# A change to a kernel

A Trainium2 kernel in raw Bass. Each change is traced through the code before it is run; then its result is given, and at the end why.

## The inputs

From the reference program:

~~~python
D_MODEL = 1024
BATCH = 1
SEQ = 256
DEPTH = 2
N_MIXERS = 2
SSM_EXPAND = 2
SSM_D_INNER = SSM_EXPAND * D_MODEL
SSM_HEADDIM = 64
SSM_N_HEADS = SSM_D_INNER // SSM_HEADDIM
SSM_N_GROUPS = 8
SSM_HEADS_PER_GROUP = SSM_N_HEADS // SSM_N_GROUPS
SSM_D_STATE = 128
SSM_CONV_K = 4
SSM_CHUNK = 128
SSM_CONV_DIM = SSM_D_INNER + 2 * SSM_N_GROUPS * SSM_D_STATE
SSM_IN_DIM = SSM_D_INNER + SSM_CONV_DIM + SSM_N_HEADS
ATTN_HEAD_DIM = 64
ATTN_N_HEADS = D_MODEL // (2 * ATTN_HEAD_DIM)
ATTN_V_DIM = 2 * ATTN_HEAD_DIM
ATTN_QKV_DIM = 3 * D_MODEL
ROT_DIM = ATTN_HEAD_DIM // 4
ROPE_THETA = 500000.0
Q_BLOCK = 128
MOE_GROUPS = 4
MOE_EXPERTS_PER_GROUP = 8
MOE_N_EXPERTS = MOE_GROUPS * MOE_EXPERTS_PER_GROUP
MOE_TOP_K = 2
MOE_D_FF = 512
MOE_BLOCK = 128
DEEPNORM_ALPHA = (2 * DEPTH) ** 0.25
DEEPNORM_BETA = (8 * DEPTH) ** -0.25
NORM_EPS = 1e-5
N_SSM_LAYERS = (DEPTH + N_MIXERS - 1) // N_MIXERS
N_ATTN_LAYERS = DEPTH // N_MIXERS
N_META = 16
EXPAND = 2
BLOCK = 128
def setup_inputs(seed=0):
    out = dict(first_inputs(seed))
    for name, value in second_inputs(seed + 1).items():
        if name != "x":
            out[name + "_2"] = value
    return out
def setup_inputs(seed=0):
    import zlib
    import numpy as np
    out = dict(_drawn_inputs(seed))
    spreads = {}
    factors = {'ssm_d': 5.437,
     'ssm_norm_w': 3.256,
     'attn_lam_k2': 3.53,
     'attn_subln_w': 5.825,
     'norm_g_2': 6.636,
     'mla_g_q_lat_2': 8.0,
     'mla_g_kv_lat_2': 8.0,
     'mla_g_qn_2': 8.0,
     'mla_g_kn_2': 8.0,
     'swa_g_qn_2': 8.0,
     'swa_g_kn_2': 8.0,
     'swa_sink_2': 8.0,
     'lru_b_a_2': 64.0,
     'lru_b_x_2': 63.924,
     'lru_conv_b_2': 8.0}
    for name, (base, spread) in spreads.items():
        noise = np.random.default_rng([zlib.crc32(name.encode()), seed]).standard_normal(out[name].shape)
        drawn = base * np.exp(spread * noise) if base else spread * noise
        out[name] = jnp.asarray(drawn.astype(out[name].dtype))
    for name, factor in factors.items():
        out[name] = (out[name] * factor).astype(out[name].dtype)
    return out
~~~

## The kernel

This version passes the check below. Parts that the changes do not touch are left out, as marked.

~~~python
import itertools
import math
from contextlib import ExitStack
import numpy as np
import concourse.bass as bass
from concourse import mybir
ALU = mybir.AluOpType
ACT = mybir.ActivationFunctionType
AXX = mybir.AxisListType.X
F32 = mybir.dt.float32
BF16 = mybir.dt.bfloat16
I32 = mybir.dt.int32
U32 = mybir.dt.uint32
U16 = mybir.dt.uint16
NSLOT = 7
# ... lines 16 to 38 left out
class Sig:
    def __init__(self, sem, keys, after=None):
        self.sem, self.keys, self.raised, self.after = sem, list(keys), 0, after
        at = after.end if after else 0
        self.value = {k: at + i + 1 for i, k in enumerate(self.keys)}
        self.end = at + len(self.keys)
    def __call__(self, *key):
        return self.sem, self.value[key]
    def up(self, *key):
        assert self.keys[self.raised] == key, (self.keys[self.raised], key)
        assert not self.after or self.after.raised == len(self.after.keys)
        self.raised += 1
        return self.sem, 1
class Steps:
    def __init__(self, sem):
        self.sem, self.n = sem, 0
    def __call__(self):
        return self.sem, self.n
    def up(self):
        self.n += 1
        return self.sem, 1
class Banks:
    def __init__(self, banks):
        self.banks, self.i, self.gone, self.at = list(banks), 0, {}, {}
    def take(self, key, gone):
        b = self.banks[self.i % len(self.banks)]
        self.i += 1
        before, self.gone[id(b)], self.at[key] = self.gone.get(id(b)), gone, b
        return b, before
    def hold(self, key):
# ... lines 69 to 74 stand in the diff
    def __getitem__(self, key):
        return self.at[key]
def each(*ranges):
    return list(itertools.product(*ranges))
def bc(ap, axis, n):
    a = ap.unsqueeze(axis)
    s = list(a.shape)
    s[axis] = n
    return a.broadcast_to(s)
def area(t, at, shape):
    n = int(np.prod(shape))
    ap = t[:, at:at + n]
    if len(shape) == 2:
        ap = ap.rearrange("p (a b) -> p a b", a=shape[0])
    elif len(shape) == 3:
        ap = ap.rearrange("p (a b c) -> p a b c", a=shape[0], b=shape[1])
    elif len(shape) == 4:
        ap = ap.rearrange("p (a b c d) -> p a b c d", a=shape[0], b=shape[1], c=shape[2])
    return ap
class Arena:
    def __init__(self, t, size, at=0):
        self.t, self.size, self.at = t, size, at
    def __call__(self, *shape):
        n = int(np.prod(shape))
        assert self.at + n <= self.size, (self.at, n, self.size)
        a = area(self.t, self.at, shape)
        self.at += n
        return a
def build(nc, A, out):
    ctx = ExitStack()
    with ctx:
# ... lines 106 to 109 left out
        def sig(name, *ranges):
            return Sig(sem(name), each(*ranges))
        def then(before, *ranges):
            return Sig(before.sem, each(*ranges), before)
        ps = [ctx.enter_context(nc.psum_tensor(f"ps{i}", [128, 512], F32)) for i in range(8)]
        ring_t = sb("ring", [128, NSLOT, 4096])
# ... lines 116 to 145 left out
        def kview(k, n, n0=0, w=None):
            return lambda v: v[:, 0:k * n].rearrange("p (k n) -> p k n", k=k)[:, :, n0:n0 + (w or n)]
        def src(w, r0, r1, c0, c1):
            return w[r0:r1, c0:c1].rearrange("(k p) n -> p k n", p=128)
        def project(e, bout, lhs, rhs, ks, start=True, stop=True):
            ks = list(ks)
            for k in ks:
                i = e.matmul(bout, lhs(k), rhs(k), start=start and k == ks[0], stop=stop and k == ks[-1])
            return i
        G8, U8, H8 = range(8), range(8), range(8)
        ident_in = sem("ident_in")
        consts, late, ln_in, small_in, stored = sem("consts"), sem("late"), sem("ln_in"), sem("small_in"), sem("stored")
# ... lines 158 to 161 left out
        turned = Sig(sem("turned"), [(s, t, n) for s in ("x0", "m0", "f0", "m1") for t in range(2) for n in range(2)])
        xT_in = Sig(sem("xT_in"), [k for k in turned.keys if k[0] != "x0" or k[2] == 0])
        ln_var, ln_rs = Sig(sem("ln_var"), NORMS), Sig(sem("ln_rs"), NORMS)
        ln_out = Sig(sem("ln_out"), [k + (i,) for k in NORMS for i in range(2)])
# ... lines 166 to 173 left out
        tr_x, mm_cb, xd_in, Bl_in = sig("tr_x", G8), sig("mm_cb", G8), sig("xd_in", G8), sig("Bl_in", G8)
# ... lines 175 to 179 left out
        mm_y, mm_off, yv_in, off_in = sig("mm_y", G8), sig("mm_off", G8), sig("yv_in", G8), sig("off_in", G8)
# ... lines 181 to 193 left out
        last_mm = Sig(sem("last_mm"), [(l, n, t) for l, t, n in each(L2, range(2), range(2))])
# ... lines 195 to 201 left out
        qkv_mm, qkv_in = Sig(sem("qkv_mm"), QKV), Sig(sem("qkv_in"), QKV)
        roped = sig("roped", range(2), range(2))
        TQK = [(0, 0), (0, 1), (1, 0), (1, 1)]
        qkT_mm = Sig(sem("qkT_mm"), [k + (i,) for k in TQK for i in range(2)])
        qkT_in = Sig(sem("qkT_in"), qkT_mm.keys)
# ... lines 207 to 211 left out
        spl_abs, spl_ln = then(dt_abs, range(1)), then(dt_ln, range(1))
        ZR = [(0, 2), (0, 0), (0, 1), (1, 2), (1, 0), (1, 1)]
        z_sq, z_var, z_rs = Sig(y_sq.sem, ZR, y_sq), Sig(y_var.sem, ZR, y_var), Sig(sem("z_rs"), ZR)
        mz_in, mzT_in = then(ygT_in, range(1)), then(cs_in, range(1))
        mx_in = then(mzT_in, range(1))
        z_in = Sig(y_norm.sem, ZR[1:], y_norm)
        z_mm = Sig(tr_y.sem, [k + (n,) for k in ZR for n in range(2 if k[0] or k[1] < 2 else 1)], tr_y)
        zT_in = Sig(gated.sem, [k + (n,) for k in ZR[1:] for n in range(2)], gated)
        lat_mm = Sig(out_mm.sem, each((2, 0, 1), range(2)), out_mm)
        lat_in, lat_m = then(mz_in, range(2), range(2)), then(off_in, (1, 0))
        kp_in, hm_zero = then(dtA_in, range(1)), then(sl_rs, range(1))
        cleared = then(hm_zero, range(1))
        l_sq, l_var, l_rs, l_in = (sig(n, (2, 0, 1)) for n in ("l_sq", "l_var", "l_rs", "l_in"))
        LT = [(0, 0), (0, 1), (0, 2), (1, 0), (1, 1)]
        lT_mm, lT_in = Sig(sem("lT_mm"), LT), Sig(sem("lT_in"), LT)
        eg_mm, eg_in = then(mm_S, range(16)), then(expa_e, range(16))
        PQ = [(u, t) for u in U8 for t in range(2 if 0 < u < 4 else 3)]
        pq_mm, pk_mm = Sig(mm_y.sem, PQ, mm_y), Sig(mm_off.sem, [k for k in PQ if k[0] < 5], mm_off)
        pq_in = Sig(sem("pq_in"), [(u, t) for u in U8 for t in range(2 if u else 3)])
        pk_in = Sig(sem("pk_in"), [k for k in pq_in.keys if k[0] < 5])
        pq_m, pk_m, kp_u = then(dte_d, range(4, 8)), then(e_sub, (4,)), sig("kp_u", range(4))
        NR = [(0, 0), (1, 0)] + [x for u in range(1, 8) for x in ([(0, u), (1, u)] if u <= 4 else [(0, u)])]
        nr_sq, nr_var, nr_rs, nr_in = (Sig(sem(n), NR) for n in ("nr_sq", "nr_var", "nr_rs", "nr_in"))
        TU = [(i, u, j) for i, u in NR for j in range(3 if u < 4 else 2)]
        tu_mm, tu_in = Sig(sem("tu_mm"), TU), Sig(sem("tu_in"), TU)
        es_mm = Sig(mm_seg.sem, [(u, j, t) for u in U8 for j in range(2) for t in range(2 if j else 3)], mm_seg)
        es_exp = then(nega_e, U8, range(2), range(3))
        es_max, sk_exp, ep_in = sig("es_max", U8, range(2)), sig("sk_exp", range(4, 8), range(2)), sig("ep_in", U8, range(2))
        tp_mm = sig("tp_mm", U8, range(2), range(3))
        tp_a = Sig(sem("tp_a"), [(u, j, k) for u in U8 for j in range(2) for k in ((0, 1, 2) if u < 4 else (0, 2))])
        tp_v = Sig(sem("tp_v"), [(u, j, 1) for u in range(4, 8) for j in range(2)])
        ev_mm, ev_in, mv_in = sig("ev_mm", U8, range(2)), sig("ev_in", U8, range(2)), then(acT_in, range(1, 4))
        EO = [(0, 0, t, i) for t in range(2) for i in range(2)] + [(0, 8, 0, 0), (0, 8, 1, 0), (0, 0, 2, 0)] + [
            (0, 8, 0, 1), (0, 8, 1, 1), (0, 8, 2, 0)] + [
            (1, k, t, 0) for k in (0, 8) for t in ((2, 0, 1) if k else range(3))]
# ... lines 247 to 255 stand in the diff
            def __init__(self):
                self.sems = [sem(f"slot{i}") for i in range(NSLOT)] + [rows_in[0]]
                self.arrived, self.gone, self.chunks = [0] * NSLOT + [16 * 3], [None] * (NSLOT + 1), {}
                self.order = list(range(NSLOT + 1))
            def add(self, key, pieces, gone, slots=NSLOT):
                s = next(x for x in self.order if x < slots)
                self.last(s)
                self.arrived[s] += 16 * pieces
                self.chunks[key] = (s, self.arrived[s], self.gone[s])
                self.gone[s] = gone
            def last(self, s):
                self.order.remove(s)
                self.order.append(s)
            def view(self, *key):
                s = self.chunks[key][0]
                return xl[:, :] if s == NSLOT else ring_t[:, s, :]
            def __call__(self, *key):
                s, n, _ = self.chunks[key]
                return self.sems[s], n
            def before(self, *key):
                return self.chunks[key][2]
        ring = Ring()
        AHEAD = [[("qkv", 0, 0), ("qkv", 0, 1), ("qkv", 0, 2), ("qkv", 1, 2)],
                 [("lat", 0), ("lat", 1), ("eg", 0), ("uq", 0)]]
        for g in range(8):
            ring.add(("w", g), 1, mm_z(g))
            if g % 2 == 0:
                ring.add(("BC", g // 2), 1, mm_conv(g + 1, 1))
        for k0 in (0, 8):
            for n in range(2):
                ring.add(("wo", k0, n), 1, out_mm(k0, 1, n))
# ... lines 287 to 298 left out
        ring.gone[NSLOT - 1] = sc_mm(7, 1)
        for x in (NSLOT - 1, ring.chunks["ao", 0][0], ring.chunks["ao", 1][0]):
            ring.last(x)
        ring_moe(1)
        E = NSLOT - 2
        ring.add(("lat", 0), 1, lat_mm(1, 0), E)
        ring.add(("lat", 1), 1, lat_mm(1, 1), E)
        ring.add(("eg", 0), 1, eg_mm(3), E)
        ring.add(("uq", 0), 1, pq_mm(1, 1), E)
        ring.add(("ukv",), 1, pk_mm(3, 1), E)
        ring.add(("uq", 1), 1, pq_mm(3, 1), E)
        ring.add(("eg", 1), 1, eg_mm(7), E)
        ring.add(("eg", 2), 1, eg_mm(11), E)
        ring.add(("sq", 0), 1, pq_mm(5, 2), E)
        ring.add(("skv",), 1, pk_mm(4, 2), E)
        ring.add(("eg", 3), 1, eg_mm(15), E)
        ring.add(("sq", 1), 1, pq_mm(7, 2), E)
        ring.add(("eo", 0, 0), 1, eo_mm(0, 0, 2, 0), E)
        for n, k0 in ((0, 8), (1, 0), (1, 8)):
            ring.add(("eo", n, k0), 1, eo_mm(n, k0, 1 if n and k0 else 2, 0), E)
        for cb in range(8):
            if cb == 0 or cb == 4:
                if cb == 0:
                    ring.add(("ow", 0), 1, og_mm(0, 1), E)
                ring.add(("lru", cb // 4), 1, lr_mm(cb + 3, 7), E)
            if cb < 7:
                ring.add(("ow", cb + 1), 1, og_mm(cb + 1, 1), E)
        for k0 in (0, 8):
            for n in range(2):
                ring.add(("oo", k0, n), 1, oo_mm(k0, n, 1), E)
        ygT = area(big, 0, (16, 256))
        m = Arena(small, 704)
        dt, dtA, acum, nega, expa, dte = m(2, 32), m(2, 32), m(2, 32), m(32), m(2, 32), m(32)
        t1, t2 = m(2, 32), m(2, 32)
        ssq, rsg = m(4), m(4)
        m = Arena(work, 7680)
        wdt = m(8, 32)
        zs, cv, cs = m(2, 2, 256), m(4, 256), m(2, 4, 256)
        xdt, xD, yv = m(2, 256), m(2, 256), m(2, 256)
        dec = m(2, 4, 128)
        segr, acT = lnb, zs[0:32, 0, 0, :]
        xde, Bl, S0 = m(256), m(128), m(256)
        m = Arena(small, 704)
        st, mv, rs_ = m(2, 2, 6), m(2, 2), m(2)
        m(2)
        gl, el, mk, wg, rk, oh, tmp = m(2, 8), m(2, 32), m(2, 32), m(2, 32), m(2, 32), m(2, 32), m(2, 32)
        gm, mx, mi, fi, s4 = m(2, 4), m(2, 8), m(2, 8), m(2, 8), m(2, 8)
        mxg, fe = m(2, 8), m(2, 8)
        wres, wtmp = m(2, 32), m(2, 32)
        m = Arena(work, 7680)
        S, SW, SWT = m(2, 2, 128), m(2, 2, 128), m(2, 2, 128)
        Sb = m(512).bitcast(BF16).rearrange("p (i t n) -> p i t n", i=2, t=2)
        xgT, sg, hs, hT = m(2, 8, 256), m(512), m(512), m(4, 128)
        rest = xgT[:, 1].rearrange("p k n -> p (k n)").rearrange("p (t n) -> p t n", t=2)
        ys, hb = area(big, 0, (1024,)), big[:, 1024:4096].bitcast(BF16).rearrange("p (i t n) -> p i t n", i=3, t=2)
        mst = small[:, 696:700]
        gx, hx, hTx = area(big, 2048, (512,)), area(big, 2560, (512,)), area(big, 3072, (4, 128))
        m = Arena(small, 704)
        cosT, sinT, ang, a2 = m(2, 8), m(2, 8), m(2, 8), m(2, 8)
        pf, lp, lam = m(2), m(2), m(4)
        mxs, sums, ss = [m(2, 2), m(2, 2)], [m(2, 2), m(2, 2)], m(4, 2)
        u4 = [m(2, 64) for _ in range(4)]
# ... lines 361 to 388 left out
        yT = area(big, 0, (16, 272))
# ... lines 390 to 397 left out
        ii, aa, tt = ([m(2, 2, 272), m(2, 2, 272)] for _ in range(3))
# ... lines 399 to 405 left out
        ab, eb, ob = Banks(ps), Banks(ps), Banks(ps)
# ... lines 407 to 414 left out
        def tensor_in(e, g, part):
            i = g % 2
            wv = kview(8, 512)(ring.view("w", g))
            wb = kview(8, 512)(ring.view("BC", g // 2))
            half, j = part // 2, part % 2
            if half < 2:
# ... lines 421 to 426 left out
                lw = wv[:, :, 256 + 128 * j:384 + 128 * j] if half == 0 else \
                    wb[:, :, 256 * j + 128 * i:256 * j + 128 * i + 128]
                last = project(e, ps[2 + half][:, j * 256:(j + 1) * 256], lambda k: lw[:, k, :],
# ... lines 430 to 432 left out
            else:
                if j == 0:
                    e.wait_ge(*(zs_in(g - 1) if g else ring("w", 0)))
                last = project(e, ps[7][:, j * 256:(j + 1) * 256], lambda k: xT[:, k, j * 128:(j + 1) * 128],
                               lambda k: wv[:, k, 0:256], range(8))
                if j == 1:
                    last.then_inc(*mm_z.up(g))
        def tensor_scan(e, g, part):
            i = g % 2
            BT, CT = cs[:, i, 2, :], cs[:, i, 3, :]
            if part == 0:
                e.wait_ge(*cs_in(g))
                if g:
                    e.wait_ge(*yv_in(g - 1))
# ... lines 447 to 456 left out
                last.then_inc(*mm_cb.up(g))
            elif part == 1:
                if g == 0:
                    for t in range(2):
                        b = ps[4 + t]
                        e.matmul(b[:, :], identb, negU.rearrange("p a b -> p (a b)"), start=True, stop=True)
                        for hh in range(4):
                            last = e.matmul(b[:, hh * 128:(hh + 1) * 128],
                                            dtA[:, t, hh:hh + 1].broadcast_to([128, 128]),
                                            triu, start=False, stop=True, skip_group_check=True)
# ... lines 467 to 472 left out
            elif part == 2:
                e.wait_ge(*dec_in(g))
                for t in range(2):
                    for hh in range(4):
                        last = e.matmul(ps[0][:, t * 256 + hh * 64:t * 256 + hh * 64 + 64], dec[:, t, hh, :],
                                        xdt[:, t, hh * 64:(hh + 1) * 64], start=True, stop=True)
# ... lines 479 to 490 left out
        def tensor_out(e, k0, t, n):
            if t == 0:
                e.wait_ge(*ring("wo", k0, n))
            if k0 == 0 and n == 0:
                e.wait_ge(*ygT_in(6))
            if k0 == 0 and t == 1:
                e.wait_ge(*(zs_in(7) if n == 0 else dec_d(7, 1)))
            if k0 == 8 and t == 0 and n == 0:
                e.wait_ge(*ygT_in(7))
            wv = kview(8, 512)(ring.view("wo", k0, n))
            project(e, oacc[t][n][:, :], lambda k: ygT[:, k, t * 128:(t + 1) * 128], lambda k: wv[:, k - k0, :],
                    range(k0, k0 + 8), start=k0 == 0, stop=k0 == 8).then_inc(*out_mm.up(k0, t, n))
        def tensor_router(e, l, bank, turn, idle):
# ... lines 504 to 506 left out
            for t in range(2):
# ... lines 508 to 520 left out
                for n in range(2):
                    e.wait_ge(*xT_in(s, t, n))
                    last = project(e, bank[t][:, 0:36], lambda k: xT[:, k, t * 128:(t + 1) * 128],
# ... lines 524 to 566 left out
        def tensor_hidden(e, l, p):
# ... lines 568 to 572 left out
            for name, b, done in (("mg", gate_b, gate_mm), ("mu", up_b, up_mm)):
# ... lines 574 to 577 left out
                for a in range(2):
# ... lines 579 to 581 left out
                    w = kview(8, 512)(ring.view(name, l, p, a))
# ... lines 583 to 594 left out
        def tensor_down(e, l, p):
            e.wait_ge(*hT_in(l, p))
            for n in range(2):
                e.wait_ge(*ring("md", l, p, n))
                w = kview(8, 512)(ring.view("md", l, p, n))
# ... lines 600 to 662 left out
        def tensor_crowded(e, l, i, x):
            xp, xd = Sig(x_pe, X_PE), Sig(x_dve, X_DVE)
            wgv, wuv, wdv = (kview(8, 512)(ring_t[:, n, :]) for n in spare[l])
            e.wait_ge(x_dma, 64)
            for t in range(2):
                for b, wv in ((ps[0], wgv), (ps[1], wuv)):
                    last = project(e, b[:, :], lambda k: xT[:, k, t * 128:(t + 1) * 128], lambda k: wv[:, k, :], range(8))
# ... lines 670 to 675 left out
                for n in range(2):
                    project(e, macc[t][n][:, :], lambda f: hTx[:, f, :], lambda f: wdv[:, 4 * n + f, :],
                            range(4), start=False, stop=False).then_inc(*xp.up(t, f"d{n}"))
        def scalar_crowded(e, l, i, x):
            xp, xd, xa = Sig(x_pe, X_PE), Sig(x_dve, X_DVE), Sig(x_act, X_ACT)
# ... lines 681 to 685 left out
        def vector_crowded(e, l, i, x):
            xp, xd, xa = Sig(x_pe, X_PE), Sig(x_dve, X_DVE), Sig(x_act, X_ACT)
# ... lines 688 to 704 left out
        def tensor_qkv(e, hg, w, t, ks=range(8)):
# ... lines 706 to 711 left out
            wv = kview(8, 512)(ring.view("qkv", hg, w))
            last = project(e, ab["qkv", hg, w, t][:, :], lambda k: xT[:, k, t * 128:(t + 1) * 128],
                           lambda k: wv[:, k, :], ks, start=ks[0] == 0, stop=ks[-1] == 7)
# ... lines 715 to 728 left out
        def tensor_scores(e, hd):
            hg, hh = hd // 4, hd % 4
# ... lines 731 to 741 left out
            for q0, k1 in ((0, 128), (128, 256)):
                for c, b in enumerate(bb):
                    pr = slice(64 * c, 64 * c + 64)
                    last = e.matmul(b[:, q0:q0 + k1], qT[hg][pr, hh, q0:q0 + 128], kT[hg][pr, hh, 0:k1], start=False,
                                    stop=True, skip_group_check=True)
# ... lines 747 to 756 left out
        def tensor_values(e, hd):
            hg, hh = hd // 4, hd % 4
# ... lines 759 to 765 left out
            v = vs_[hg][:, :, hh * 128:(hh + 1) * 128]
# ... lines 767 to 782 left out
        def tensor_attn_out(e, half, t, n):
            if half == 0:
                b, gone = ab.hold(("acc", t, n))
# ... lines 786 to 790 left out
            wv = kview(4, 1024)(ring.view("ao", half))[:, :, n * 512:(n + 1) * 512]
            for hp in range(2):
                e.wait_ge(*oT_in(half, hp))
                k = 4 * half + 2 * hp
                last = project(e, b[:, :], lambda k: oT[:, k, t * 128:(t + 1) * 128], lambda k: wv[:, k % 4, :],
# ... lines 796 to 873 left out
        def tensor_gate(e, n):
# ... lines 875 to 879 left out
            j, wv = n % 4, kview(8, 512)(ring.view("eg", n // 4))
            project(e, b[:, 0:272], lambda k: wv[:, k, j * 128:(j + 1) * 128], lambda k: xT[:, k, 0:272],
# ... lines 882 to 895 left out
        def tensor_rows(e, name, u, wv, cols, evict, evict_m, done):
            for t in range(3):
# ... lines 898 to 900 left out
                if t < 2:
                    last = project(e, b[:, 0:cols], lambda k: xT[:, k, t * 128:(t + 1) * 128], wv, range(8))
                else:
                    last = meta_proj(e, b, lambda k: mzT[:, k, :], wv, range(8), cols)
                last.then_inc(*done.up(u, t))
        def tensor_proj_q(e, u):
            if u < 4:
# ... lines 908 to 911 left out
                wq = kview(3, 768)(ring.view("uq", u // 2))
                for t in range(2):
# ... lines 914 to 916 left out
                    project(e, b[:, 0:384], lambda k: cqT[:, k, t * 128:(t + 1) * 128],
                            lambda k: wq[:, k, (u % 2) * 384:(u % 2) * 384 + 384], range(3)).then_inc(*pq_mm.up(u, t))
                if u == 0:
# ... lines 920 to 924 left out
                    wm = [kview(3, 768)(ring.view("uq", i)) for i in range(2)]
# ... lines 926 to 929 left out
            else:
                if u % 2 == 0:
                    e.wait_ge(*ring("sq", u // 2 - 2))
                wv = kview(8, 512)(ring.view("sq", u // 2 - 2))
                o = (u % 2) * 256
                tensor_rows(e, "pq", u, lambda k: wv[:, k, o:o + 256], 256, pq_in, pq_m, pq_mm)
        def tensor_proj_kv(e, u):
            if u < 4:
# ... lines 938 to 940 left out
                wkv = kview(2, 2048)(ring.view("ukv"))
                for t in range(2):
# ... lines 943 to 945 left out
                    project(e, b[:, :], lambda k: ckT[:, k, t * 128:(t + 1) * 128],
# ... lines 947 to 955 left out
            elif u == 4:
                e.wait_ge(*ring("skv"))
                wv = kview(8, 512)(ring.view("skv"))
                tensor_rows(e, "pk", u, lambda k: wv[:, k, :], 512, pk_in, pk_m, pk_mm)
# ... lines 960 to 1050 left out
        def tensor_even_out(e, n, k0, t, part=None):
            if k0 == 0 and not part:
                b, gone = eb.hold(("eo", n, t))
# ... lines 1054 to 1056 left out
            if t == (2 if n and k0 else 0) and not part:
                e.wait_ge(*ring("eo", n, k0))
                e.wait_ge(*(ev_in(3, 1) if k0 == 0 else ev_in(6, 1)))
            if (n, k0, t, part) in ((0, 8, 0, 1), (1, 8, 2, None)):
                e.wait_ge(*ev_in(7, 1))
            wv = kview(8, 512)(ring.view("eo", n, k0))
            cut = 6 if k0 else 4
            ks = range(8) if part is None else range(cut, 8) if part else range(cut)
            nt = 16 if t == 2 else 128
            first, final = k0 == 0 and ks[0] == 0, k0 == 8 and ks[-1] == 7
            if t == 2:
                last = meta_proj(e, b, lambda k: yT[:, k0 + k, 256:272], lambda k: wv[:, k, :], ks, 512, first, final)
            else:
                last = project(e, b[:, :], lambda k: yT[:, k0 + k, t * 128:t * 128 + nt], lambda k: wv[:, k, :], ks,
                               first, final)
            last.then_inc(*eo_mm.up(n, k0, t, part or 0))
            if k0 == 8 and n == 0 and part != 0:
                eb.give(b, eo_in(n, t))
        def tensor_even(e):
            e.wait_ge(*mzT_in(0))
            for t in (2, 0, 1):
# ... lines 1078 to 1080 left out
                for c, (a0, cols) in enumerate(((0, 512), (512, 192))):
# ... lines 1082 to 1088 left out
                    wv = kview(8, cols)(ring.view("lat", c))
                    if t < 2:
                        for n in range(2):
                            e.wait_ge(*zT_in(0, t, n))
                            last = project(e, b[:, 0:cols], lambda k: xT[:, k, t * 128:(t + 1) * 128],
                                           lambda k: wv[:, k, :], range(4 * n, 4 * n + 4), n == 0, n == 1)
                    else:
                        last = meta_proj(e, b, lambda k: mzT[:, k, :], lambda k: wv[:, k, :], range(8), cols)
# ... lines 1097 to 1161 left out
        def tensor_odd_first(e, name, c0, c1):
            e.wait_ge(*ring("ow", 0))
            wv = kview(8, 512)(ring.view("ow", 0))
            done, gone_in, skip = (oc_mm, oc_in, 0) if name == "oc" else (og_mm, og_in, 16)
            d0 = max(c0, skip)
            for j in range(2):
                if c0 == 0:
# ... lines 1169 to 1172 left out
                last = project(e, eb[name, 0, j][:, d0 - skip:c1 - skip], lambda k: wv[:, k, o:o + 128],
# ... lines 1174 to 1176 left out
        def tensor_odd_conv(e, cb):
            e.wait_ge(*ring("ow", cb))
            wv = kview(8, 512)(ring.view("ow", cb))
            for j in range(2):
                b, gone = eb.take(("oc", cb, j), oc_in(cb, j))
                if gone:
                    e.wait_ge(*gone)
                project(e, b[:, 0:272], lambda k: wv[:, k, j * 128:(j + 1) * 128], lambda k: xT[:, k, 0:272],
                        range(8)).then_inc(*oc_mm.up(cb, j))
        def tensor_odd_gate(e, cb):
            wv = kview(8, 512)(ring.view("ow", cb))
            for j in range(2):
                b, gone = eb.take(("og", cb, j), og_in(cb, j))
                if gone:
                    e.wait_ge(*gone)
                project(e, b[:, 0:256], lambda k: wv[:, k, 256 + j * 128:256 + (j + 1) * 128],
                        lambda k: xT[:, k, 16:272], range(8)).then_inc(*og_mm.up(cb, j))
        def tensor_odd_gates(e, cb):
            if cb % 4 == 0:
                e.wait_ge(*ring("lru", cb // 4))
            wl = ring.view("lru", cb // 4).rearrange("p (a r n e) -> p a r n e", a=2, r=2, n=8)
            e.wait_ge(*oc_in(cb, 1))
            for i, (ki, j, r) in enumerate(each(range(2), range(2), range(2))):
                b, gone = eb.take(("lr", cb, i), lr_in(cb, i))
                if gone:
                    e.wait_ge(*gone)
# ... lines 1203 to 1208 stand in the diff
            tensor_rms(e, 1, 1)
            tensor_odd_first(e, "og", 0, 144)
            eb.give(eb["eo", 1, 1], eo_in(1, 1))
            e.wait_ge(*zT_in(1, 1, 1))
# ... lines 1213 to 1239 stand in the diff
                e.matmul(ps[6][:, 0:128], ones[:, :], ones[:, :], start=True, stop=True)
            e.wait_ge(ident_in, 16)
            for t in range(2):
                e.wait_ge(x_in[t], 16)
                for n in range(2):
                    tensor_turn(e, "x0", t, n, ps[2 * t + n])
            for i in range(5):
                e.matmul(ps[6][:, 0:128], ones[:, :], ones[:, :], start=True, stop=True)
            e.wait_ge(*xT_in("x0", 1, 0))
            e.wait_ge(*xT_v(1))
            tensor_in(e, 0, 0)
            tensor_in(e, 0, 1)
            e.wait_ge(consts, 64)
            for t in range(2):
                last = project(e, ps[4][:, t * 32:t * 32 + 32], lambda k: xT[:, k, t * 128:(t + 1) * 128],
                               lambda k: wdt[:, k, :], range(8))
            last.then_inc(*dt_mm.up(0))
            tensor_in(e, 0, 2)
            tensor_in(e, 0, 3)
            e.wait_ge(*dtA_in(0))
            for t in range(2):
                e.matmul(ps[5][:, t * 32:t * 32 + 32], triu, dtA[:, t, :], start=True, stop=True)
            e.matmul(ps[5][:, 64:96], ones[:, :], dtA[:, 0, :], start=True, stop=True)
            for t in range(2):
                last = e.matmul(ps[6][0:32, t * 128:(t + 1) * 128], dtA[:, t, :], triu, start=True, stop=True)
            last.then_inc(*acum_mm.up(0))
# ... lines 1266 to 1282 left out
            banks = []
            for what in ("lg0", "lg1", "turn0", "turn1"):
# ... lines 1285 to 1287 left out
                banks.append(b)
            tensor_router(e, 1, banks[0:2], banks[2:4], ab["acc", 0, 0])
            rank_b.append(ab["acc", 0, 1])
            count_b.append(banks[3])
# ... lines 1292 to 1314 left out
        def scalar_mamba(e):
# ... lines 1316 to 1333 left out
            for g in range(8):
                e.wait_ge(*mm_cb(g))
# ... lines 1336 to 1511 left out
        def scalar_gate(e, n):
            e.wait_ge(*eg_mm(n))
            e.activation(yT[:, n, :], eb["eg", n][:, 0:272], ACT.Silu).then_inc(*eg_in.up(n))
# ... lines 1515 to 1649 left out
        def scalar_odd_gate(e, cb):
            if cb > 1:
                e.wait_ge(*y_in(cb - 2))
            for j in range(2):
                e.wait_ge(*og_mm(cb, j))
                e.activation(sgt[cb % 2][:, j, 16:272], eb["og", cb, j][:, 0:256], ACT.Silu).then_inc(*og_in.up(cb, j))
        def scalar_root(e, cb):
            e.wait_ge(*sq_in(cb))
            e.activation(tt[cb % 2], tt[cb % 2], ACT.Sqrt).then_inc(*rt_in.up(cb))
        def scalar_odd(e):
            scalar_odd_gate(e, 0)
            for cb in range(8):
                i = cb % 2
                if cb > 1:
                    e.wait_ge(*b_in(cb - 2))
                for x, (ki, j, r) in enumerate(each(range(2), range(2), range(2))):
                    e.wait_ge(*lr_mm(cb, x))
                    e.activation((rr, ii)[ki][i][:, j, r, 16 * r:272], eb["lr", cb, x][:, 16 * r:272], ACT.Sigmoid,
                                 bias=C(("ba", "bx")[ki], 16 * r + 2 * cb + j)).then_inc(*lr_in.up(cb, x))
                e.wait_ge(*lr_in(cb, 3))
                if cb > 1:
                    e.wait_ge(*y_in(cb - 2))
                for dst, scale, done in ((tt[i], spl, lt_in), (aa[i], sp3, la_in)):
                    for j, r in each(range(2), range(2)):
                        at = 16 * r + 2 * cb + j
                        a = e.activation(dst[:, j, r, 16 * r:272], rr[i][:, j, r, 16 * r:272], ACT.Tanh if done is lt_in else ACT.Exp,
                                         scale=scale[:, at:at + 1])
                        a.then_inc(*(done.up(cb) if j and r else as_.up()))
                if cb:
                    scalar_root(e, cb - 1)
# ... lines 1680 to 1690 stand in the diff
            scalar_mixed(e, 0, (ps[1], ps[4]))
            scalar_moe(e, 0)
            scalar_attention(e)
            scalar_mixed(e, 1, (ab["turn0",], ab["turn1",]))
            scalar_moe(e, 1)
            scalar_even(e)
            scalar_odd(e)
        def vector_conv(e, g, half):
            e.wait_ge(*mm_conv(g, half))
            if g:
                e.wait_ge(*cs_in(g - 1))
            for j in range(2):
                blk = 2 * g + j if half == 0 else 16 + 8 * j + g
                b = ps[2 + half][:, j * 256:(j + 1) * 256]
                o = cv[:, 2 * half + j, :]
                e.tensor_scalar(o, b, C("conv_w", 4 * blk + 3), C("conv_b", blk), ALU.mult, ALU.add).then_inc(*vs.up())
                for s in range(1, 4):
                    e.wait_ge(*vs())
                    i = e.scalar_tensor_tensor(out=o[:, s:256], in0=b[:, 0:256 - s], scalar=C("conv_w", 4 * blk + 3 - s),
                                               in1=o[:, s:256], op0=ALU.mult, op1=ALU.add)
                    i.then_inc(*(conv.up(g, half) if j == 1 and s == 3 else vs.up()))
        def vector_mamba(e):
            for t in range(2):
                e.wait_ge(*turned("x0", t, 1))
                e.tensor_copy(xT[:, 4:8, t * 128:(t + 1) * 128],
                              ps[2 * t + 1][:, :].rearrange("p (k t) -> p k t", k=4)).then_inc(*xT_v.up(t))
# ... lines 1717 to 1739 left out
            for g in range(8):
                i, hs_ = g % 2, slice(4 * g, 4 * g + 4)
                x4 = ps[0][:, :].rearrange("p (t h q) -> p t h q", t=2, h=4)
                if g:
                    e.wait_ge(rows_in[g % 2], 16 * ((g + 1) // 2))
                    e.wait_ge(*mm_y(g - 1))
                    for t in range(2):
                        for hh in range(4):
                            a = e.scalar_tensor_tensor(
                                out=dec[:, t, hh, :], in0=segr[:, i, hh * 256 + 128 * t:hh * 256 + 128 * t + 128],
                                scalar=acum[:, t, 4 * g + hh:4 * g + hh + 1], in1=mask, op0=ALU.subtract, op1=ALU.add)
                            a.then_inc(*(dec_d.up(g, t) if hh == 3 else vs.up()))
# ... lines 1752 to 1767 left out
                e.wait_ge(*mm_cb(g))
# ... lines 1769 to 1779 left out
                e.tensor_tensor(yv, ps[0][:, :].rearrange("p (t n) -> p t n", t=2), xD, ALU.add).then_inc(*yv_in.up(g))
# ... lines 1781 to 1785 left out
                e.wait_ge(*yv_in(g))
# ... lines 1787 to 1796 left out
        def vector_residual(e, t, n, acc, done):
            hh = h[:, t, n * 512:(n + 1) * 512]
            e.wait_ge(*done(t, n))
            e.scalar_tensor_tensor(out=hh, in0=hh, scalar=ALPHA, in1=acc[n][:, :], op0=ALU.mult,
# ... lines 1801 to 1953 left out
        C2 = float((np.array([TP - C1], np.float32).view(np.uint32) & np.uint32(0xFFFFF000)).view(np.float32)[0])
# ... lines 1955 to 2068 left out
        def vector_rms_turned(e, s, t):
            gname, nt = ("ng0", "ng1")[s], (128, 128, 16)[t]
            c0 = 128 * t if s == 0 else (16, 144, 0)[t]
            for n in range(2):
                e.wait_ge(*z_mm(s, t, n))
                e.tensor_tensor(xT[:, 4 * n:4 * n + 4, c0:c0 + nt],
# ... lines 2075 to 2155 left out
        def vector_values(e, u, j):
# ... lines 2157 to 2159 left out
            e.tensor_tensor(yT[:, hd, :], yT[:, hd, :], eb["ev", u, j][:, 0:272], ALU.mult).then_inc(*ev_in.up(u, j))
# ... lines 2161 to 2164 left out
        def vector_even_res(e, n, t):
            e.wait_ge(*eo_mm(n, 8, t, 1 if n == 0 and t < 2 else 0))
            hh, b = hrows(t)[:, n * 512:(n + 1) * 512], eb["eo", n, t]
            if t == 2:
                e.wait_ge(late, 80)
            if t < 2:
                e.tensor_tensor(hh, hh, b[:, :], ALU.add).then_inc(*eo_in.up(n, t))
            else:
                vector_meta_sum(e, hh[0:16], hh[0:16], [b[32 * j:32 * j + 16, :] for j in range(4)], eo_in.up(n, t))
# ... lines 2174 to 2274 left out
        def vector_odd_scan(e, cb):
# ... lines 2276 to 2279 left out
            e.wait_ge(*b_in(cb))
            e.wait_ge(*la_in(cb))
            if cb:
                e.wait_ge(*y_in(cb - 1))
            for j in range(2):
                e.tensor_tensor_scan(hf[:, j, 0, :], aa[i][:, j, 0, :], tt[i][:, j, 0, :], 0.0, ALU.mult,
                                     ALU.add).then_inc(*vs.up())
                back = slice(271, 15, -1)
                e.tensor_tensor_scan(hf[:, j, 1, back], aa[i][:, j, 1, back], tt[i][:, j, 1, back], 0.0, ALU.mult,
                                     ALU.add).then_inc(*vs.up())
            e.wait_ge(*vs())
            real = slice(16, 272)
            e.tensor_tensor(hf[:, :, 0, real], hf[:, :, 0, real], hf[:, :, 1, real], ALU.add).then_inc(*vs.up())
            e.wait_ge(*vs())
            e.wait_ge(*og_in(cb, 1))
            e.tensor_tensor(yT[:, 2 * cb:2 * cb + 2, real], hf[:, :, 0, real], sgt[i][:, :, real],
                            ALU.mult).then_inc(*y_in.up(cb))
        def vector_odd(e):
            for x in ii + tt + aa:
                e.memset(x[:, :, 1, 0:16], 0.0).then_inc(*vs.up())
            e.wait_ge(*vs())
            vector_odd_conv(e, 0)
            for cb in range(8):
                if cb < 7:
                    vector_odd_conv(e, cb + 1)
                if cb:
# ... lines 2306 to 2316 stand in the diff
            e.memset(xT[:, :, 256:384], 0.0).then_inc(*zeroed.up("xT"))
            vector_mamba(e)
            e.wait_ge(*z_sq(0, 2))
            e.tensor_scalar(mst[0:16, 0:1], mst[0:16, 0:1], EPS2, None, ALU.add).then_inc(*z_var.up(0, 2))
            for t in range(2):
                vector_ln(e, "m0", t, oacc[t], lambda t, n: out_mm(8, t, n))
            vector_route(e, 0, (ps[0], ps[2]))
            vector_moe(e, 0)
            vector_attention(e)
            for t in range(2):
                vector_ln(e, "m1", t, [ab["acc", t, n] for n in range(2)], lambda t, n: ao_mm(1, t, n))
            vector_route(e, 1, (ab["lg0",], ab["lg1",]))
            vector_moe(e, 1)
            vector_even(e)
            vector_odd(e)
        def pool_rsqrt(e, x, before, done):
            n = halves[:, 0:int(np.prod(x.shape[1:]))]
            if len(x.shape) == 3:
                n = n.rearrange("p (a b) -> p a b", a=x.shape[1])
            e.wait_ge(*before)
            e.tensor_tensor(x, x, n[0:x.shape[0]], ALU.pow).then_inc(*done)
        def gpsimd(e):
            for g in range(8):
                pool_rsqrt(e, rsg[:, 0:2], y_var(g), y_rs.up(g))
            pool_rsqrt(e, mst[0:16, 0:1], z_var(0, 2), z_rs.up(0, 2))
            for t in range(2):
# ... lines 2343 to 2381 left out
        def sync_load(e, w, *key):
            if ring.before(*key):
                e.wait_ge(*ring.before(*key))
            e.dma_start(ring.view(*key)[:, 0:w.shape[-1]], w).then_inc(ring(*key)[0], 16)
# ... lines 2386 to 2396 left out
        def sync(e):
            w0 = kview(8, 512)(ring.view("w", 0))
# ... lines 2399 to 2418 left out
            for k0 in (0, 8):
                for n in range(2):
                    sync_load(e, A["ssm_out"][k0 // 4 + n], "wo", k0, n)
# ... lines 2422 to 2426 left out
            for n in range(2):
                sync_load(e, A["attn_out"][n], "ao", n)
            sync_moe(e, 1)
            sync_load(e, A["w_lat0"], "lat", 0)
            sync_load(e, A["w_lat1"], "lat", 1)
            sync_load(e, A["w_eg"][0], "eg", 0)
            sync_load(e, A["w_uq"][0], "uq", 0)
            sync_crowds(e, 1)
            sync_load(e, A["w_ukv"], "ukv")
            sync_load(e, A["w_uq"][1], "uq", 1)
            sync_load(e, A["w_eg"][1], "eg", 1)
            sync_load(e, A["w_eg"][2], "eg", 2)
            sync_load(e, A["w_sq"][0], "sq", 0)
            sync_load(e, A["w_skv"], "skv")
            sync_load(e, A["w_eg"][3], "eg", 3)
            sync_load(e, A["w_sq"][1], "sq", 1)
            for n in range(2):
                for k0 in (0, 8):
                    sync_load(e, A["even_out"][k0 // 4 + n], "eo", n, k0)
            for cb in range(8):
                if cb == 0:
                    sync_load(e, A["w_odd"][0], "ow", 0)
                if cb % 4 == 0:
                    sync_load(e, A["w_lru"][cb // 4], "lru", cb // 4)
                if cb < 7:
                    sync_load(e, A["w_odd"][cb + 1], "ow", cb + 1)
# ... lines 2453 to 2459 stand in the diff
            tensor(e)
        @block.sync
        def _(e):
            sync(e)
        @block.vector
        def _(e):
            vector(e)
        @block.scalar
        def _(e):
            scalar(e)
        @block.gpsimd
        def _(e):
            gpsimd(e)
def host_layout(I):
    f = np.float32
    D = {}
    c = np.ascontiguousarray
    D["x"] = I["x"]
    p, q = np.arange(128)[:, None], np.arange(128)[None, :]
    D["cF"] = c(np.stack([(p == q), (p <= q), (p < q)], 1).astype(f))
    bits = lambda a: (np.ascontiguousarray(a, dtype=f).view(np.uint32) >> 16).astype(np.uint16)
    cb = np.zeros((128, 8, 128), f)
    cb[:, 0] = p == q
    cb[:, 1:5] = np.where(p > q, NEG, 0.0)[:, None]
    cb[:, 5] = cb[:, 7] = np.where(q > p, NEG, 0.0)
    D["cB"] = bits(cb)
# ... lines 2486 to 2545 left out
    for name, key in (("wg", "moe_w_gate"), ("wu", "moe_w_up")):
        D[name] = I[key].reshape(2, 16, 2, 2, 4, 128, 512).transpose(0, 1, 3, 5, 2, 4, 6).reshape(2, 16, 2, 128, 4096)
# ... lines 2548 to 2575 left out
    I = {k: np.asarray(v) for k, v in inputs.items()}
# ... lines 2577 to 2587 left out
~~~

## The check

Each version is built for the chip and then run in the instruction-level simulator with its race detector on. The run must end, and the outputs must be finite and agree with the reference within bounds. A version can fail by a data race, a semaphore race, a deadlock, NaN or inf, wrong values, a read of memory that it has not written, or a refusal by the build. The simulator fills memory that was never written with NaN and refuses most reads of bytes that still belong to an earlier tile.

## Change 1, to the kernel above

~~~diff
--- before.py
+++ after.py
@@ -69,6 +69,9 @@
         b = self.banks.pop(self.i % len(self.banks))
         self.at[key] = b
         return b, self.gone.get(id(b))
+    def oldest(self, key):
+        self.i %= len(self.banks)
+        return self.hold(key)
     def give(self, b, gone):
         self.banks.append(b)
         self.gone[id(b)] = gone
@@ -247,9 +250,10 @@
         eo_mm = Sig(sem("eo_mm"), EO)
         eo_in = Sig(sem("eo_in"), [(0, 0), (0, 1), (0, 2), (1, 2), (1, 0), (1, 1)])
         oc_mm, og_mm, lr_mm = then(mm_conv, G8, range(2)), then(mm_z, G8, range(2)), then(tr_x, G8, G8)
-        oo_mm = then(mm_cb, (0, 8), range(2), range(2))
+        oo_mm, oo_half = then(mm_cb, (0, 8), range(2), range(2)), sig("oo_half", range(1))
         oc_in, sq_in, b_in, y_in = then(conv, G8, range(2)), then(xd_in, G8), then(dec_d, G8), then(dec_in, G8)
-        oo_in = then(yv_in, range(2), range(2))
+        oo_in = Sig(yv_in.sem, [(0, 0, 0), (0, 1, 0), (1, 0, 0), (1, 1, 0), (1, 1, 256)], yv_in)
+        OUT = ((0, 0, 0, 512), (0, 1, 0, 512), (1, 0, 0, 512), (1, 1, 0, 256), (1, 1, 256, 256))
         og_in, lr_in, lt_in = then(zs_in, G8, range(2)), then(mx_in, G8, G8), then(Bl_in, G8)
         la_in, rt_in, ix_in = then(dec_e, G8), then(S0_in, G8), then(y_rs, G8)
         class Ring:
@@ -1203,6 +1207,30 @@
                 c0 = 16 * r
                 e.matmul(b[:, c0:272], wl[:, ki, r, (2 * cb + j) % 8, :], xc[cb % 2][:, j, c0:272], start=True,
                          stop=True).then_inc(*lr_mm.up(cb, i))
+        def tensor_odd_out(e, k0, k1, n):
+            c0 = k0 // 8 * 8
+            e.wait_ge(*ring("oo", c0, n))
+            if n == 0:
+                e.wait_ge(*y_in(k1 // 2 - 1))
+            wv = kview(8, 512)(ring.view("oo", c0, n))
+            for t in range(2):
+                if k0 == 0:
+                    b, gone = eb.oldest(("oo", t, n))
+                    if gone:
+                        e.wait_ge(*gone)
+                b, y = eb["oo", t, n], lambda k: yT[:, k, 16 + t * 128:144 + t * 128]
+                if k1 == 16 and n and t:
+                    for c in (0, 256):
+                        for k in range(k0, k1):
+                            last = e.matmul(b[:, c:c + 256], y(k), wv[:, k - c0, c:c + 256], start=False, stop=True,
+                                            skip_group_check=True)
+                        if c == 0:
+                            last.then_inc(*oo_half.up(0))
+                else:
+                    last = project(e, b[:, :], y, lambda k: wv[:, k - c0, :], range(k0, k1), start=k0 == 0,
+                                   stop=k1 == (14 if n and t else 16))
+                if k0 != 8:
+                    last.then_inc(*oo_mm.up(c0, n, t))
         def tensor_odd(e):
             e.wait_ge(*zT_in(1, 0, 1))
             tensor_odd_first(e, "oc", 0, 144)
@@ -1213,27 +1241,16 @@
             tensor_odd_first(e, "oc", 144, 272)
             tensor_odd_first(e, "og", 144, 272)
             for cb in range(8):
+                if cb == 7:
+                    tensor_odd_out(e, 0, 8, 0)
                 tensor_odd_gates(e, cb)
                 if cb < 7:
                     tensor_odd_conv(e, cb + 1)
                     tensor_odd_gate(e, cb + 1)
-            for t in range(2):
+            tensor_odd_out(e, 0, 8, 1)
+            for k0, k1 in ((8, 14), (14, 16)):
                 for n in range(2):
-                    b, gone = eb.hold(("oo", t, n))
-                    if gone:
-                        e.wait_ge(*gone)
-            for k0, k1, ready in ((0, 8, 3), (8, 14, 6), (14, 16, 7)):
-                c0 = k0 // 8 * 8
-                for n in range(2):
-                    e.wait_ge(*ring("oo", c0, n))
-                    wv = kview(8, 512)(ring.view("oo", c0, n))
-                    for t in range(2):
-                        if n == 0 and t == 0:
-                            e.wait_ge(*y_in(ready))
-                        last = project(e, eb["oo", t, n][:, :], lambda k: yT[:, k, 16 + t * 128:144 + t * 128],
-                                       lambda k: wv[:, k - c0, :], range(k0, k1), start=k0 == 0, stop=k1 == 16)
-                        if k0 != 8:
-                            last.then_inc(*oo_mm.up(c0, n, t))
+                    tensor_odd_out(e, k0, k1, n)
         def tensor(e):
             e.wait_ge(*zeroed("ones"))
             for i in range(10):
@@ -1680,11 +1697,10 @@
                 if cb < 7:
                     scalar_odd_gate(e, cb + 1)
             scalar_root(e, 7)
-            for n in range(2):
-                for t in range(2):
-                    e.wait_ge(*oo_in(n, t))
-                    e.dma_start(out[0, t * 128:t * 128 + 128, n * 512:(n + 1) * 512],
-                                h[:, t, n * 512:(n + 1) * 512]).then_inc(stored, 16)
+            for n, t, c, w in OUT:
+                e.wait_ge(*oo_in(n, t, c))
+                e.dma_start(out[0, t * 128:t * 128 + 128, n * 512 + c:n * 512 + c + w],
+                            h[:, t, n * 512 + c:n * 512 + c + w]).then_inc(stored, 16)
         def scalar(e):
             e.dma_start(cF[:, :, :], A["cF"]).then_inc(ident_in, 16)
             scalar_mamba(e)
@@ -2306,11 +2322,10 @@
                     vector_odd_scan(e, cb - 1)
                 vector_odd_square(e, cb)
             vector_odd_scan(e, 7)
-            for n in range(2):
-                for t in range(2):
-                    hh = h[:, t, n * 512:(n + 1) * 512]
-                    e.wait_ge(*oo_mm(8, n, t))
-                    e.tensor_tensor(hh, hh, eb["oo", t, n][:, :], ALU.add).then_inc(*oo_in.up(n, t))
+            for n, t, c, w in OUT:
+                hh = h[:, t, n * 512 + c:n * 512 + c + w]
+                e.wait_ge(*(oo_half(0) if w == 256 and c == 0 else oo_mm(8, n, t)))
+                e.tensor_tensor(hh, hh, eb["oo", t, n][:, c:c + w], ALU.add).then_inc(*oo_in.up(n, t, c))
         def vector(e):
             e.memset(ones[:, :], 1.0).then_inc(*zeroed.up("ones"))
             e.memset(halves[:, :], -0.5).then_inc(*vs.up())
@@ -2453,7 +2468,7 @@
             for k0 in (0, 8):
                 for n in range(2):
                     sync_load(e, A["odd_out"][k0 // 4 + n], "oo", k0, n)
-            e.wait_ge(stored, 64)
+            e.wait_ge(stored, 80)
         block = ctx.enter_context(nc.Block())
         @block.tensor
         def _(e):
~~~

### Trace

1. The hunks, in order.
   - `Banks.oldest` sets `self.i %= len(self.banks)`, then calls `hold`.
   - `oo_half` is a new one-key signal. `oo_in` goes to five keys on `yv_in.sem`. `OUT` is a new list (n, t, c, w).
   - `tensor_odd_out` is new: it covers four `eb` banks, the `oo` ring chunks and `yT`, and splits the last bank into columns 0:256 and 256:512.
   - `tensor_odd`: the first output half for n=0 moves before gates(7), the n=1 half comes after them, then (8,14) and (14,16).
   - `scalar_odd`: five output DMAs instead of four.
   - `vector_odd`: five residual adds from PSUM instead of four.
   - `sync`: `wait_ge(stored, 80)` instead of 64.

2. `oldest`. If `i` is 27 and eight banks are listed, `i` becomes 3 and `hold` pops index 3. The next call pops index 3 of seven, the following bank. If the index was the last, the modulo brings it to 0. Both paths return `self.gone.get(id(b))`, and the caller does `if gone: e.wait_ge(*gone)`. Can a later `take` hand out a held bank? No: `pop` removed it from the list and no `give` follows.

3. Holding before gates(7). Could this deadlock? After two holds, gates(7) takes eight banks from whatever remains. If eight were free, six remain, and the seventh take waits `lr_in(7, 0)`. The scalar engine raises that after `lr_mm(7, 0)`, already issued by then, so it can be met. The held banks' own `gone` signals belong to takes before gates(7). The latest candidate is `og_in(7, j)`, which needs `og_mm(7, j)` and `y_in(5)`. `y_in(5)` comes from `vector_odd_scan(e, 5)` in trip cb=6, which depends on nothing of gates(7). No cycle there. How many banks are free depends partly on left-out `give` lines.

4. Ring chunks. The add order is ow0, lru0, ow1, ow2, ow3, ow4, lru1, ow5, ow6, ow7, oo(0,0), oo(0,1), oo(8,0), oo(8,1), over E=5 slots. Five back gives these waits:
   - oo(0,0) waits `og_mm(4, 1)`.
   - oo(0,1) waits the gone of lru1, `lr_mm(7, 7)`.
   - oo(8,0) waits `og_mm(5, 1)`.
   - oo(8,1) waits `og_mm(6, 1)`.
   
   Does anything before gates(7) need oo(0,1)? Only `tensor_odd_out(e, 0, 8, 0)` runs there, and it waits `ring("oo", 0, 0)`. The n=1 call stands after the loop, past `lr_mm(7, 7)`. This is why n=1 was not moved, and it closes.

5. Reads of `yT`. The wait is `y_in(k1 // 2 - 1)`: k1=8 gives y_in(3), 14 gives y_in(6), 16 gives y_in(7). `y_in(cb)` covers rows 2cb and 2cb+1, so rows 0-7, 8-13 and 14-15 are ready. The n=1 calls follow an n=0 call with the same k1 on the same queue, so the wait carries over. Later vector writes go to other rows.

6. Counts of `oo_mm`. Keys are (0,0,0), (0,0,1), (0,1,0), (0,1,1), (8,0,0) and so on. The calls raise (0,0,t), (0,1,t), nothing for k0=8, then (8,n,t) with c0 = 14//8*8 = 8. The order agrees with the assertion in `up`.
   - `oo_half.up(0)` is raised once, waited at value 1.
   - `oo_in` keys match `OUT` in order: (0,0,0), (0,1,0), (1,0,0), (1,1,0), (1,1,256). The scalar engine waits in the same order.
   - Five DMAs of 16 make 80, as `sync` waits.

7. The extra semaphore. `sig("oo_half", range(1))` allocates one more of the hardware semaphores. Many signals are made by left-out lines, so the total cannot be formed; nothing printed shows it exhausted.

8. Accumulation in bank ("oo",1,1). The first project has `start=k0 == 0` on 512 columns and sets the written bits everywhere. For (8,14) `stop` is true at k=13. The split matmuls have `start=False` and `skip_group_check=True`. Would the second half overwrite? The Trainium skill's PSUM page says a matmul without `first_mm` adds where the bit is set, and `last_mm` has no effect. Both halves add k=14 and 15 to k=0..13. Values are right. The other banks stop at k=15.

9. Legality. The new vector adds read one PSUM operand and one SBUF operand, and write SBUF `h`. The last two DMAs read `h` slices of 256 columns after `oo_in`. Bytes of `h` for c=0 and c=256 are disjoint, so the DMA of the first half does not meet the add of the second.

10. The same bank from two engines. Tensor issues, for n=t=1, k1=16:
   - c=0: k=14, 15 into `b[:, 0:256]`, then `last.then_inc(*oo_half.up(0))`.
   - c=256: k=14, 15 into `b[:, 256:512]`, then `oo_mm.up(8, 1, 1)`.
   
   Vector, at OUT entry (1,1,0,256), does `e.wait_ge(*(oo_half(0) ...))` and reads `eb["oo", 1, 1][:, 0:256]`. Is anything between `oo_half` and the second pair of matmuls making tensor wait for that read? The loop over `c` holds no wait. Does anything make vector wait for the second pair? Only the next entry, (1,1,256), waits `oo_mm(8, 1, 1)`. So the read of columns 0:256 and the writes of columns 256:512 are unordered.

11. Do disjoint columns help? The bank is one [128, 512] fp32 tensor, exactly 2 KiB per partition, and both accesses cover all four quadrants. The Trainium skill's PSUM page says a TensorE write together with a VectorE read on one bank and quadrant raises a collision even at disjoint columns, and that guarding must be by bank and quadrant. The previous version had one wait per bank, after its last matmul.

12. Might timing keep them apart? Vector first finishes the (1,0) add of 512 elements after `oo_mm(8, 1, 0)`. Four 256-column matmuls run meanwhile, and their speed depends on operand dtypes declared in left-out lines. A delay is no ordering: vector may start as soon as `oo_half` rises, with two matmuls into that bank still to run.

13. The other `OUT` entries wait `oo_mm(8, n, t)`, raised by the final matmul of the bank, so no other bank is shared this way. In the early section the held n=0 banks are read only after their k=15 matmul.

14. Weighing. Ring order, bank rotation, signal counts, `yT` readiness and accumulation all close. The one open fault is in the last bank: `oo_half` releases the vector read while tensor still writes the other half of the same PSUM bank. A semaphore shortage at build is possible but not shown. The forecast is a PSUM bank conflict reported as a data race, with the remaining doubt being whether the check orders accesses by bank or by bytes.

Verdict before the run: it fails with a data race (chance of passing: 20 in 100).

### Result

The version failed with a data race.

~~~text
PsumBankConflict: PSUM bank conflict (core 0): DVE READ(ps0) and the earlier PE WRITE(ps0) both use PSUM bank 0, partitions 0-31, and nothing orders them: the earlier instruction is PE instruction #5008 and engine DVE is only synchronized with PE instructions through #5006.
Prior Instruction I-6926 :  PE Matmult out=[dt.float32@ps0_set+256:[[512, 128], [1, 256]]] in=[dt.float32@ring_set+16128:[[28672, 128], [1, 256]], dt.float32@big_set+4224:[[4352, 128], [1, 128]]] start_tensor_calc=False stop_tensor_calc=True tile_size=(128, 128) tile_position=(0, 0)  update:S[mm_cb]++1
Current Instruction I-10374 : DVE TensorTensor wait:S[oo_half]>=1 out=[dt.float32@h_set+1536:[[2048, 128], [1, 256]]] in=[dt.float32@h_set+1536:[[2048, 128], [1, 256]], dt.float32@ps0_set:[[512, 128], [1, 256]]] op=AluOpType.add  update:S[yv_in]++1
~~~

## Trying a fix

Step 10 found it: the DVE add waiting `oo_half` reads ps0 columns 0:256, synchronized only through PE #5006, while PE #5008, raising `mm_cb`, writes ps0+256. The halves need separate banks; delaying `oo_half` until `oo_mm` would remove the early add and store.

~~~diff
--- before.py
+++ after.py
@@ -1215,19 +1215,14 @@
             wv = kview(8, 512)(ring.view("oo", c0, n))
             for t in range(2):
-                if k0 == 0:
-                    b, gone = eb.oldest(("oo", t, n))
-                    if gone:
-                        e.wait_ge(*gone)
-                b, y = eb["oo", t, n], lambda k: yT[:, k, 16 + t * 128:144 + t * 128]
-                if k1 == 16 and n and t:
-                    for c in (0, 256):
-                        for k in range(k0, k1):
-                            last = e.matmul(b[:, c:c + 256], y(k), wv[:, k - c0, c:c + 256], start=False, stop=True,
-                                            skip_group_check=True)
-                        if c == 0:
-                            last.then_inc(*oo_half.up(0))
-                else:
-                    last = project(e, b[:, :], y, lambda k: wv[:, k - c0, :], range(k0, k1), start=k0 == 0,
-                                   stop=k1 == (14 if n and t else 16))
+                w = 256 if n and t else 512
+                for c in range(0, 512, w):
+                    if k0 == 0:
+                        b, gone = eb.oldest(("oo", t, n, c))
+                        if gone:
+                            e.wait_ge(*gone)
+                    last = project(e, eb["oo", t, n, c][:, 0:w], lambda k: yT[:, k, 16 + t * 128:144 + t * 128],
+                                   lambda k: wv[:, k - c0, c:c + w], range(k0, k1), start=k0 == 0, stop=k1 == 16)
+                    if k1 == 16 and w == 256 and c == 0:
+                        last.then_inc(*oo_half.up(0))
                 if k0 != 8:
                     last.then_inc(*oo_mm.up(c0, n, t))
@@ -2326,5 +2321,5 @@
                 hh = h[:, t, n * 512 + c:n * 512 + c + w]
                 e.wait_ge(*(oo_half(0) if w == 256 and c == 0 else oo_mm(8, n, t)))
-                e.tensor_tensor(hh, hh, eb["oo", t, n][:, c:c + w], ALU.add).then_inc(*oo_in.up(n, t, c))
+                e.tensor_tensor(hh, hh, eb["oo", t, n, c][:, 0:w], ALU.add).then_inc(*oo_in.up(n, t, c))
         def vector(e):
             e.memset(ones[:, :], 1.0).then_inc(*zeroed.up("ones"))
~~~

The halves now accumulate in different held banks, so the early DVE read meets no later PE write in its bank. Each bank gets its own start and stop; signal order and the 80 count are unchanged. The new demand is a fifth bank, taken after gates(7) with its `gone` wait. Eight banks likely suffice, since no take follows. A hidden fault or a bank still held in left-out lines is the remaining doubt. Chance of passing: 88 in 100.

The patched version passed the check.

The run confirms that separate banks for the two halves remove the conflict and that a fifth bank can be held after gates(7); the patched version was not run on a chip. The patch cures the fault: the early add and store stay. It costs one more bank and splits the last output's matmuls for k=0 to 13 in two. A tensor wait on `oo_in(1, 1, 0)` before columns 256:512 would also mend it, but would give up the overlap.

## Why change 1 failed

The deciding rule is the PSUM page's: guard by bank and quadrant, not by address. Before the change, the last bank's one add waited for that bank's final matmul.

On the chip the run could go wrong when the accesses overlap. The page reports `PSUM_COLLISION`, status 1004 and mostly wrong data for colliding readers, TensorE write against VectorE read at disjoint columns included. Whether they overlap in time here was not run.

The trace in hindsight. Steps 10 and 11 decided it, and both hold.

Recounted: the ring predecessors five back are ow4, lru1, ow5 and ow6; `14//8*8` is 8; five DMAs make 80; scan 5 runs in trip 6.

The result settles step 14's doubt about bank or bytes: the checker orders by bank. It also shows the operand dtype that step 12 left open, float32. Step 3 rested partly on left-out `give` lines and step 7 on left-out semaphores. The failing version was built and reached the fourth of the five `OUT` entries, past gates(7), so neither stopped it. Step 13's finding that no other bank is shared this way stands in the code, and the patched version passed with the other adds' waits unchanged.

To carry over. When a change signals part of a PSUM bank as finished so that VectorE or ScalarE can access it early, check whether TensorE still writes any column of that bank in the same quadrants. Disjoint columns do not separate them; another bank, or a wait that orders the two accesses, does.
